# A change to a kernel

A Trainium2 kernel in raw Bass. Each change is traced through the code before it is run; then its result is given, and at the end why.

## The inputs

From the reference program:

~~~python
D_MODEL = 1024
BATCH = 1
SEQ = 256
DEPTH = 2
GRID_W = 64
CTX_LEN = 256
EPS = 1e-6
ROPE_BASE = 10000.0
QBLOCK = 128
N_MOD = 6
MLA_HEADS = 4
MLA_Q_RANK = 256
MLA_KV_RANK = 128
MLA_NOPE = 64
MLA_ROPE = 32
MLA_V = 64
MLA_SCALE = (MLA_NOPE + MLA_ROPE) ** -0.5
SWA_HEADS = 4
SWA_KV_HEADS = 2
SWA_HEAD_DIM = 64
SWA_WINDOW = 128
SWA_SCALE = SWA_HEAD_DIM ** -0.5
DIFF_HEADS = 4
DIFF_QK = 32
DIFF_V = 64
DIFF_SCALE = DIFF_QK ** -0.5
POOL_WINDOWS = (2, 4, 8, 16)
POOL_GROUP = 64
MIX_A = MLA_HEADS * MLA_V
MIX_B = SWA_HEADS * SWA_HEAD_DIM
MIX_C = DIFF_HEADS * DIFF_V
MIX_D = len(POOL_WINDOWS) * POOL_GROUP
D_MIX = MIX_A + MIX_B + MIX_C + MIX_D
IN_SIZES = (MLA_Q_RANK, MLA_KV_RANK, MLA_ROPE,
            SWA_HEADS * SWA_HEAD_DIM, SWA_KV_HEADS * SWA_HEAD_DIM, SWA_KV_HEADS * SWA_HEAD_DIM,
            2 * DIFF_HEADS * DIFF_QK, 2 * DIFF_HEADS * DIFF_QK, DIFF_HEADS * DIFF_V,
            MIX_D)
D_IN = sum(IN_SIZES)
N_EXPERT_GROUPS = 4
D_EXPERT = 512
def setup_inputs(seed: int = 0) -> dict:
    key = jax.random.key(seed)
    ks = jax.random.split(key, 24)
    f32 = jnp.float32
    def nrm(k, shape, scale):
        return jax.random.normal(k, shape, f32) * scale
    return {
        "x": nrm(ks[0], (BATCH, SEQ, D_MODEL), 1.0),
        "c": nrm(ks[1], (BATCH, D_MODEL), 1.0),
        "ctx": nrm(ks[2], (BATCH, CTX_LEN, D_MODEL), 1.0),
        "c_ctx": nrm(ks[3], (D_MODEL,), 1.0),
        "ada_w": nrm(ks[4], (DEPTH, D_MODEL, N_MOD * D_MODEL), 0.5 * D_MODEL ** -0.5),
        "ada_b": nrm(ks[5], (DEPTH, N_MOD * D_MODEL), 0.02),
        "norm_g": 1.0 + nrm(ks[6], (DEPTH, 4, D_MODEL), 0.05),
        "w_in": nrm(ks[7], (DEPTH, D_MODEL, D_IN), D_MODEL ** -0.5),
        "mla_q_gain": 1.0 + nrm(ks[8], (DEPTH, MLA_Q_RANK), 0.05),
        "mla_kv_gain": 1.0 + nrm(ks[9], (DEPTH, MLA_KV_RANK), 0.05),
        "mla_w_uq": nrm(ks[10], (DEPTH, MLA_Q_RANK, MLA_HEADS * (MLA_NOPE + MLA_ROPE)), MLA_Q_RANK ** -0.5),
        "mla_w_ukv": nrm(ks[11], (DEPTH, MLA_KV_RANK, MLA_HEADS * (MLA_NOPE + MLA_V)), MLA_KV_RANK ** -0.5),
        "swa_sink": nrm(ks[12], (DEPTH, SWA_HEADS), 0.5),
        "diff_lambda": nrm(ks[13], (DEPTH, 4, DIFF_QK), 0.1),
        "diff_subln": 1.0 + nrm(ks[14], (DEPTH, DIFF_V), 0.05),
        "pool_w": nrm(ks[15], (DEPTH, len(POOL_WINDOWS), POOL_GROUP, POOL_GROUP), POOL_GROUP ** -0.5),
        "pool_scale": 1.0 + nrm(ks[16], (DEPTH, MIX_D), 0.1),
        "w_out": nrm(ks[17], (DEPTH, D_MIX, D_MODEL), D_MIX ** -0.5),
        "router_gw": nrm(ks[18], (DEPTH, D_MODEL, N_EXPERT_GROUPS), D_MODEL ** -0.5),
        "router_gb": nrm(ks[19], (DEPTH, N_EXPERT_GROUPS), 0.01),
        "router_ew": nrm(ks[20], (DEPTH, D_MODEL, N_EXPERTS), D_MODEL ** -0.5),
        "router_eb": nrm(ks[21], (DEPTH, N_EXPERTS), 0.01),
        "exp_w_gu": nrm(ks[22], (DEPTH, N_EXPERTS, D_MODEL, 2 * D_EXPERT), D_MODEL ** -0.5),
        "exp_w_down": nrm(ks[23], (DEPTH, N_EXPERTS, D_EXPERT, D_MODEL), D_EXPERT ** -0.5),
    }
def setup_inputs(seed=0):
    import zlib
    import numpy as np
    out = dict(_drawn_inputs(seed))
    spreads = {}
    factors = {'mla_kv_gain': 8.0,
     'swa_sink': 64.0,
     'router_gb': 3.499,
     'diff_subln': 5.161,
     'router_eb': 5.585}
    for name, (base, spread) in spreads.items():
        noise = np.random.default_rng([zlib.crc32(name.encode()), seed]).standard_normal(out[name].shape)
        drawn = base * np.exp(spread * noise) if base else spread * noise
        out[name] = jnp.asarray(drawn.astype(out[name].dtype))
    for name, factor in factors.items():
        out[name] = (out[name] * factor).astype(out[name].dtype)
    return out
~~~

## The kernel

This version passes the check below. Parts that the changes do not touch are left out, as marked.

~~~python
import concourse.bass as bass
from concourse import mybir
from contextlib import ExitStack
import numpy as np
F32 = mybir.dt.float32
BF16 = mybir.dt.bfloat16
I32 = mybir.dt.int32
ALU = mybir.AluOpType
ACT = mybir.ActivationFunctionType
AX = mybir.AxisListType
ds = bass.ds
P = 128
D = 1024
KD = D // P
SEQ = 256
NTOK = 512
# ... lines 17 to 29 left out
MAXBLK = (2 * NTOK + N_EXP * (BLK - 1)) // BLK
# ... lines 31 to 38 left out
def constants():
    cols, parts = 0, []
    def put(name, a):
# ... lines 42 to 46 left out
        parts.append(full)
# ... lines 48 to 69 left out
    CST["soon"] = (0, cols)
    for name, dim, a, b in (("mla", MLA_ROPE, MLA_NOPE, MLA_QK), ("swa", SWA_D, 0, P), ("diff", DIFF_QK, 0, P)):
        put("rot_" + name, rot(dim, a, b))
        c, s = rope(dim, a, b)
        put("cos_" + name, c)
        put("sin_" + name, s)
    t = np.arange(SEQ)
    inv_count = np.zeros((P, 2, SEQ), np.float32)
    for g, w in enumerate((2, 4, 8, 16)):
        cnt = np.minimum(t - w // 2 + w, SEQ) - np.maximum(t - w // 2, 0)
        inv_count[64 * (g % 2):64 * (g % 2) + 64, g // 2] = 1.0 / cnt
    put("inv_count", inv_count.reshape(P, -1))
    put("before", np.triu(np.ones((P, P)), 1))
    q, k = np.arange(P)[:, None], np.arange(SEQ)[None]
    put("band", np.concatenate([np.where(np.abs(k - q - P * i) <= SWA_WINDOW, 0.0, NEG) for i in range(2)], 1))
    put("more", np.tile(BLK * np.arange(1, 8) + 1, (P, 1)))
    put("count", np.tile(np.arange(BLK), (P, 1)))
    put("token", np.arange(P)[:, None] + P * np.arange(4)[None])
    put("first", np.tile(4.0 - np.arange(4), (P, 1)))
    half = (np.arange(P) // DIFF_QK) % 2
    put("parity", np.stack([1 - half, half], 1))
    return np.concatenate(parts, 1)
CONSTANTS = constants()
# ... lines 93 to 99 stand in the diff
        return self.sems[name]
    def mark(self, family, *keys, by=1):
        self.count[family] = self.count.get(family, 0) + by
        for key in keys:
            assert key not in self.where, key
            self.where[key] = (family, self.count[family])
        return self.sem(family), by
    def name(self, family, key):
        self.where[key] = (family, self.count[family])
    def at(self, *key):
        if self.known is None:
            return self.sem("unknown"), 1
        family, n = self.known.where[key]
# ... lines 113 to 123 stand in the diff
        M = Marks(nc, ctx, known)
        mark, at, sem = M.mark, M.at, M.sem
        def sb(name, shape, dt=F32):
            return ctx.enter_context(nc.sbuf_tensor(name, shape, dt))
        def scratch(name, shape, dt=F32):
            return nc.dram_tensor(name, shape, dt, kind="Internal").ap()
        h_rows = [scratch(f"h_rows{L}", (NTOK if L == 0 else SEQ, D)) for L in range(DEPTH)]
        y_rows = scratch("y_rows", (BLK * (MAXBLK + 1), D))
        EXP_W = 12 * D
        W = [sb(f"weights{i}", [P, EXP_W]) for i in range(2)]
        w_gu = [W[i][:, 0:8 * D].rearrange("p (k c h n) -> p k h c n", k=KD, c=2, h=2) for i in range(2)]
        w_gu_in = [W[i][:, 0:8 * D].rearrange("p (k n) -> p k n", k=KD) for i in range(2)]
        w_dn = [W[i][:, 8 * D:12 * D].rearrange("p (k n) -> p k n", k=4) for i in range(2)]
        stage = [W[i // 3][:, i % 3 * 4 * D:(i % 3 + 1) * 4 * D] for i in range(6)]
        xT = sb("xT", [P, KD, NTOK])
        hT = sb("hT", [P, KD, NTOK])
        R1 = sb("R1", [P, 4 * D])
        rows = R1[:, :].rearrange("p (t d) -> p t d", t=4)
        oT = R1[:, :].rearrange("p (k t) -> p k t", k=KD)
        mixT = hT
        def part(region, lo, n, s=None, **kw):
            a = region[:, lo:lo + n]
            return a.rearrange(s, **kw) if s else a
        places = {}
        o = 0
        for name, n, s, kw in (("qa", 4 * NTOK, "p (h t) -> p h t", dict(h=4)), ("ka", 4 * NTOK, "p (h t) -> p h t", dict(h=4)),
                               ("bq", 2 * NTOK, "p (h t) -> p h t", dict(h=2)), ("bk", NTOK, None, {}),
                               ("dq", 4 * NTOK, "p (j v t) -> p j v t", dict(j=2, v=2)),
                               ("dk", 2 * NTOK, "p (h t) -> p h t", dict(h=2)), ("va", 4 * 256, "p (t c) -> p t c", dict(t=4)),
                               ("bv", 4 * P, "p (t c) -> p t c", dict(t=4)), ("dv", 4 * 256, "p (t c) -> p t c", dict(t=4)),
                               ("dg", 2 * NTOK, "p (j t) -> p j t", dict(j=2))):
# ... lines 155 to 158 left out
        prob = [part(R1, i * NTOK, NTOK) for i in range(4)]
        probT = [part(R1, (4 + i) * NTOK, NTOK, "p (k q) -> p k q", k=4) for i in range(2)]
        rope_c = [part(R1, 6 * NTOK + i * SEQ, SEQ) for i in range(2)]
        rope_s = [part(R1, 7 * NTOK + i * SEQ, SEQ) for i in range(2)]
# ... lines 163 to 168 left out
        lat = sb("lat", [P, 4 * NTOK])
        cq = part(lat, 0, 2 * NTOK, "p (j t) -> p j t", j=2)
        ckv = part(lat, 2 * NTOK, NTOK)
        kr = part(lat, 3 * NTOK, NTOK)
# ... lines 173 to 181 left out
        sq = [sb(f"sq{i}", [P, NTOK]) for i in range(2)]
        rstd = sb("rstd", [P, NTOK])
# ... lines 184 to 198 left out
        ada_sb = sb("ada_sb", [P, 512])
# ... lines 200 to 203 left out
        dl = sb("dl", [P, DEPTH, 4, DIFF_QK])
        dlp = sb("dlp", [P, DEPTH, 2, DIFF_QK])
        dls = sb("dls", [P, DEPTH * 2])
        neg_lam = sb("neg_lam", [P, DEPTH])
        subln = sb("subln", [P, DEPTH, 64])
        st = sb("st", [P, 8, 8])
        dstat = sb("dstat", [P, 4, 16])
        lg = sb("lg", [P, 4, 20])
        rs = sb("rs", [P, 40, 4])
        r4 = sb("r4", [P, 10, 4, 4])
        r16 = sb("r16", [P, 6, 4, 16])
        cmp7 = sb("cmp7", [P, 16, 7])
        e16 = sb("e16", [P, 5, 16])
        spos = sb("spos", [P, 2, 4], I32)
        spos_t = sb("spos_t", [P, 2, 2, 4], I32)
        spos_f = sb("spos_f", [P, 2, 2, 4])
        chosen = sb("chosen", [P, 5, 16])
        place_hot = part(lat, 0, 8 * BLK, "p (i s) -> p i s", i=8)
        block_id = part(lat, 8 * BLK, 8 * COLS, "p (i b) -> p i b", i=8)
        lgT = part(lat, 2 * NTOK, NTOK)
        zeros = sb("zeros", [P, D // 2])
        slots = sb("slots", [BLK, COLS], I32)
        slot_col = sb("slot_col", [BLK, 2], I32)
# ... lines 227 to 233 stand in the diff
        ident = C("ident")
        inv_count = C("inv_count").rearrange("p (j t) -> p j t", j=2)
        def gain(L, i, k):
            return vecT[:, L * 32 + i * 8 + k:L * 32 + i * 8 + k + 1]
        def q_tokens(L):
            return NTOK if L == 0 else SEQ
        def streams(lo, hi):
            return [(s, s * SEQ, (s + 1) * SEQ) for s in range(lo // SEQ, hi // SEQ)]
        def spans(L, w):
            return [(0, NTOK)] if (L, w) == (0, 1) else streams_of(NTOK if w == 1 else q_tokens(L))
        def streams_of(n):
            return [(lo, lo + SEQ) for lo in range(0, n, SEQ)]
        def out_plan(L):
            plan = []
            for n, span in enumerate(streams_of(q_tokens(L))):
                before = {3: [("norm", plan_span)], 5: [("h", plan_span)], 6: [("logits", plan_span)]} if n else {}
                for m in range(KD):
                    plan += before.get(m, [])
                    plan.append(("out", span, m))
                    if m:
                        plan.append(("sum", span, m - 1))
                plan += [("sum", span, KD - 1), ("add", span)]
                plan_span = span
            return plan + [("norm", plan_span), ("h", plan_span), ("logits", plan_span)]
        KINDS = ("mla", "swa", "diff")
        def units(L):
            return [(kind, qt, h) for kind in KINDS for qt in range(q_tokens(L) // P) for h in range(HEADS)]
# ... lines 261 to 265 left out
        for L in range(DEPTH):
# ... lines 267 to 273 left out
        for i in range(4):
            items.append(("ada", 0, i))
        for i in range(4):
            items.append(("in", 0, i))
        items += [("ada", 0, i) for i in range(4, 12)] + [("ada", 1, i) for i in range(12)]
        items += [("out", 0, i) for i in range(2)]
        n_stage0 = len(items)
        items += [("in", 1, i) for i in range(4)] + [("out", 1, i) for i in range(2)]
        item_no = {it: n for n, it in enumerate(items)}
        buffers = [0, 1, 2, 5, 3, 4] + [3 + (n + 2) % 3 for n in range(n_stage0 - 6)] + [n % 3 for n in range(len(items) - n_stage0)]
        def stage_source(it):
            kind, L, i = it
            if kind == "ada":
                r, kk = i // 4, i % 4
                return A["ada_w"][L].rearrange("(p k) n -> p k n", k=KD)[:, 2 * kk:2 * kk + 2, r * 2048:(r + 1) * 2048]
            if kind == "in":
                a, b = IN_CHUNKS[i]
                return A["w_in"][L].rearrange("(k p) n -> p k n", p=P)[:, :, a:b]
            return A["w_out"][L].rearrange("(k p) n -> p k n", p=P)[:, :, i * 512:(i + 1) * 512]
        def staged(it):
            kind, L, i = it
            b = stage[buffers[item_no[it]]]
            if kind == "ada":
                return b.rearrange("p (k g n) -> p k g n", k=2, g=4)
            n = IN_CHUNKS[i][1] - IN_CHUNKS[i][0] if kind == "in" else 512
            return b[:, 0:KD * n].rearrange("p (k n) -> p k n", k=KD)
        def ada_plan(L):
            return [it for it in items if it[0] == "ada" and item_no[it] >= 8] if L == 0 else []
# ... lines 302 to 319 stand in the diff
            def ada_item(S, it):
# ... lines 321 to 328 stand in the diff
                    for g in range(4):
                        mm = nc.tensor.matmul(psum[32 * g:32 * g + 32, B_ADA, :], silu_c[:, k, :], w[:, k2, g, :],
                                              start=(k == 0), stop=(k == 7), skip_group_check=True)
# ... lines 332 to 338 stand in the diff
            def norm(S, L, w, span):
                for k in range(KD):
                    square_part(S, (L, w, span), k, KD, sq[k % 2][:, 0:span[1] - span[0]])
            def project(L):
                S, nq = f"pe_in{L}", q_tokens(L)
                def tile(name, w, t, lo, hi):
                    col, _ = TILES[name]
                    m, p0 = (MLA_ROPE, MLA_NOPE) if name == "kr" else (P, 0)
                    for k in range(KD):
                        if name in ("cq0", "ckv"):
                            span = [s for s in spans(L, 1) if s[0] <= lo < s[1]][0]
                            pe.wait_ge(*at("h", L, 1, span, k))
                        if name in ("bq0", "bq1"):
                            for b in range(2):
                                c0 = b * P + int(name[2]) * 64
                                mm = nc.tensor.matmul(t[64 * b:64 * b + 64, lo:hi], w[:, k, c0:c0 + 64], hT[:, k, lo:hi],
                                                      start=(k == 0), stop=(k == KD - 1), skip_group_check=True)
                        else:
                            mm = nc.tensor.matmul(t[p0:p0 + m, lo:hi], w[:, k, col:col + m], hT[:, k, lo:hi],
                                                  start=(k == 0), stop=(k == KD - 1))
                    return mm
                for c, names in enumerate((("cq0", "cq1", "ckv", "kr"), ("bk", "bv", "bq0", "bq1"),
                                           ("dq0", "dk0", "dq1", "dk1"), ("dv0", "dv1", "u0", "u1"))):
                    it = ("in", L, c)
                    pe.wait_ge(*at("staged", item_no[it]))
                    w = staged(it)
# ... lines 365 to 371 stand in the diff
                            for name in ("ckv", "kr"):
                                mm = tile(name, w, t[name], lo, lo + SEQ)
                                if lo:
                                    used = [("used", item_no[it])] if name == "kr" else []
                                    mm.then_inc(*mark(S, ("filled", name, L), *used))
                        continue
                    for name in names:
                        t = take(name, L)
                        if name in VALUES:
                            width, tts = VALUES[name]
                            col = (C_BV - C_BQ) if name == "bv" else 0
                            for i, tt in enumerate(tts):
                                for k in range(KD):
                                    mm = nc.tensor.matmul(t[:, i * width:(i + 1) * width], hT[:, k, tt * P:(tt + 1) * P],
                                                          w[:, k, col:col + width], start=(k == 0), stop=(k == KD - 1))
                        else:
                            mm = tile(name, w, t, 0, NTOK if TILES[name][1] else nq)
                        used = [("used", item_no[it])] if name == names[-1] else []
                        mm.then_inc(*mark(S, ("filled", name, L), *used))
                        if name == "bk":
                            for j in range(2):
                                square_part(S, ("cq", L), j, 2, sq[j][:, 0:nq])
                        if name == "bq1":
                            square_part(S, ("ckv", L), 0, 1, sq[0][:, :])
            def rotate(S, L, name, x, kind, lo, hi):
                pe.wait_ge(*at("tile", L, name))
                t = take("rot", L, name)
# ... lines 399 to 401 left out
            def latent_projections(L):
# ... lines 403 to 409 left out
                for h in range(HEADS):
                    t = take("qa", L, h)
                    for j in range(2):
                        mm = nc.tensor.matmul(t[0:MLA_QK, 0:nq], w_uq[:, j, h * MLA_QK:(h + 1) * MLA_QK], cq[:, j, 0:nq],
                                              start=(j == 0), stop=(j == 1))
                    mm.then_inc(*mark(S, ("filled", "qa", L, h)))
                pe.wait_ge(*at("ckvn", L))
                for h in range(HEADS):
                    t = take("ka", L, h)
                    nc.tensor.matmul(t[0:MLA_NOPE, :], w_ukv[:, h * P:h * P + MLA_NOPE], ckv, start=True, stop=True)\
                        .then_inc(*mark(S, ("filled", "ka", L, h)))
                wv = w_ukv[:, :].rearrange("p (h c) -> p h c", h=HEADS)[:, :, MLA_NOPE:P]
                for j in range(2):
                    t = take("va", L, j)
                    for i in range(2):
                        tt = 2 * j + i
                        mm = nc.tensor.matmul(t[:, i * 256:(i + 1) * 256], ckv[:, tt * P:(tt + 1) * P], wv,
                                              start=True, stop=True)
                    mm.then_inc(*mark(S, ("filled", "va", L, j)))
                for name in ("qa0", "qa1", "qa2", "qa3", "dq0", "dk0", "dq1", "dk1"):
                    x, kind, lo, hi = ROPES[L][name]
                    rotate(S, L, name, x, kind, lo, hi)
            def mix(L):
# ... lines 433 to 438 stand in the diff
                    keys, qs = slice(NTOK - nk, NTOK), slice(qt * P, (qt + 1) * P)
                    if kind == "mla":
                        if qt == 0:
# ... lines 442 to 454 stand in the diff
                            nc.tensor.matmul(t[:, 0:SEQ], ident16[:, :], band[:, qt * SEQ:(qt + 1) * SEQ], start=False, stop=True)
                        mm = nc.tensor.matmul(t[:, nk - SEQ:nk], bqs[L][lo:lo + 64, h % 2, qs], bks[L][lo:lo + 64, SEQ:NTOK],
                                              start=True, stop=True)
                        mm.then_inc(*mark(S, ("filled", "s", L, u, 0)))
                    else:
                        if qt == 0 and h == 0:
                            pe.wait_ge(*at("dq_split", L, 1))
# ... lines 462 to 474 stand in the diff
                def values(u):
                    kind, qt, h = U[u]
                    n, k0 = (4, 0) if qt < 2 else (2, 2)
# ... lines 478 to 484 stand in the diff
                        mm = nc.tensor.matmul(t[:, 0:64], probT[u % 2][:, i, :], v, start=(i == 0), stop=(i == n - 1))
                    mm.then_inc(*mark(S, ("filled", "o", L, u)))
# ... lines 487 to 493 stand in the diff
                        mm.then_inc(*mark(S, ("filled", "mT", L, kind, j)))
                per = len(U) // 3
                for i in range(len(U) + 3):
                    if i < len(U):
                        scores(i)
                    if 2 <= i < len(U) + 2:
                        turn(i - 2)
                    if i >= 3:
                        values(i - 3)
                    if i in (per + 7, 2 * per + 7):
                        merge(KINDS[(i - 7) // per - 1])
                    while done < len(ada) and done * len(U) <= i * len(ada):
                        ada_item(S, ada[done])
                        _, la, ia = ada[done]
                        done += 1
                        if ia % 4 == 1 and (la, ia) != (0, 5):
                            ada_turn(S, *((la, ia // 4 - 1) if ia // 4 else (la - 1, 2)))
                if ada:
                    ada_turn(S, 1, 2)
                for j in range(2):
                    pe.wait_ge(*at("dg", L, j))
                    t = take("pool", L, j)
                    nc.tensor.matmul(t[:, 0:nq], w_pool[:, j, :], dgs[L][:, j, 0:nq], start=True, stop=True)\
                        .then_inc(*mark(S, ("filled", "pool", L, j)))
                merge("diff")
            def project_out(L):
# ... lines 520 to 522 left out
                for i, (what, span, *rest) in enumerate(out_plan(L)):
                    lo, hi = span
                    if what == "out":
# ... lines 526 to 530 left out
                        t = take("oT", L, lo, m)
# ... lines 532 to 541 left out
                    elif what == "logits":
                        pe.wait_ge(*at("small_w", L))
                        t = take("lgT", L, lo)
# ... lines 545 to 548 left out
            def route(L):
                S, nt = f"pe_route{L}", q_tokens(L) // P
                pe.wait_ge(*at("lgT", L))
                t = take("lg", L)
# ... lines 553 to 555 left out
                for tt in range(nt):
                    for half in range(2):
                        t = take("hr", L, tt, half)
# ... lines 559 to 561 left out
                if L == DEPTH - 1:
                    for tt in range(nt):
                        for half in range(2):
                            t = take("xr", tt, half)
                            for i in range(4):
                                mm = nc.tensor.transpose(t[:, i * P:(i + 1) * P], xT[:, 4 * half + i, tt * P:(tt + 1) * P], ident)
                            mm.then_inc(*mark(S, ("filled", "xr", tt, half)))
                pe.wait_ge(*at("chosen", L))
                t = take("rk", L)
                nc.tensor.matmul(t[:, 0:(nt + 1) * 16], C("before"), chosen[:, 4 - nt:5, :], start=True, stop=False)
                for i in range(nt):
                    mm = nc.tensor.matmul(t[:, (i + 1) * 16:(nt + 1) * 16], ones[:, :],
                                          chosen[:, 4 - nt + i, :].unsqueeze(1).to_broadcast([P, nt - i, 16]),
                                          start=False, stop=(i == nt - 1))
                mm.then_inc(*mark(S, ("filled", "rk", L)))
                pe.wait_ge(*at("slot_hot", L))
                t = take("st", L)
                for i in range(2 * nt):
                    mm = nc.tensor.matmul(t[0:BLK, 0:COLS], place_hot[:, i, :], block_id[:, i, :], start=(i == 0), stop=(i == 2 * nt - 1))
                mm.then_inc(*mark(S, ("filled", "st", L)))
                if L == DEPTH - 1:
                    for half in range(2):
                        pe.wait_ge(*at("diagonal", half))
                        t = take("amp_row", half)
# ... lines 586 to 593 stand in the diff
                act_turned, actT_ready, y_done = sem(f"act_turned{L}"), sem(f"actT_ready{L}"), sem(f"y_done{L}")
                def turn_x(g):
                    pe.wait_ge(x_rows, g + 1)
                    pe.sem_inc(sem("pe_hold"), 1)
                    for k in range(KD):
                        mm = nc.tensor.transpose(xt_ps[:, k * BLK:(k + 1) * BLK], xg[:, k * P:(k + 1) * P], ident[0:BLK, 0:BLK])
                    mm.then_inc(x_turned, 1)
                def gate_up(g, place):
                    pe.wait_ge(x_ready, g + 1)
                    for k in range(KD):
                        for j in range(2):
                            mm = nc.tensor.matmul(gu_ps[64 * j:64 * j + 64, :], xgT[:, k, :], w_gu[place][:, k, j, :, :],
                                                  start=(k == 0), stop=(k == KD - 1), skip_group_check=True)
                    mm.then_inc(gu_done, 1)
                def turn_act(g):
                    pe.wait_ge(act_ready, g + 1)
                    for c in range(2):
                        mm = nc.tensor.transpose(at_ps[:, c * P:(c + 1) * P], act_rows[:, c * P:(c + 1) * P], ident)
                    mm.then_inc(act_turned, 1)
                def down(g, place):
                    pe.wait_ge(actT_ready, g + 1)
                    for kk in range(4):
                        for j in range(2):
                            mm = nc.tensor.matmul(y_ps[64 * j:64 * j + 64, :],
                                                  actT[:, kk % 2, (kk // 2) * 64:(kk // 2) * 64 + 64],
                                                  w_dn[place][:, kk, j * 512:(j + 1) * 512],
                                                  start=(kk == 0), stop=(kk == 3), skip_group_check=True)
# ... lines 621 to 652 left out
            def turn_combined(S, L, span):
                lo, hi = span
                for tt in range(lo // P, hi // P):
                    pe.wait_ge(*at("y_norm", L, tt))
                for kk in range(KD // 2):
                    t = take("yT", L, lo, kk)
                    for i in range(2):
                        for tt in range(2):
                            mm = nc.tensor.transpose(t[:, (2 * i + tt) * P:(2 * i + tt + 1) * P],
                                                     ya[lo // P + tt][:, (2 * kk + i) * P:(2 * kk + i + 1) * P], ident)
                    mm.then_inc(*mark(S, ("filled", "yT", L, lo, kk)))
            S0 = "pe_start"
            for key in (("soon",), ("ones",), ("vec_rows",)):
                pe.wait_ge(*at(*key))
            t = take("vec")
            nc.tensor.transpose(t[:, 0:74], vec_rows[0:74, :], ident[0:74, 0:74])
            nc.tensor.transpose(t[:, P:P + 96], bias_rows[0:96, :], ident[0:96, 0:96])\
                .then_inc(*mark(S0, ("filled", "vec")))
            pe.wait_ge(*at("x_rows"))
            for k in range(KD):
                t = take("x0", k)
                for tt in range(4):
                    mm = nc.tensor.transpose(t[:, tt * P:(tt + 1) * P], rows[:, tt, k * P:(k + 1) * P], ident)
                mm.then_inc(*mark(S0, ("filled", "x0", k)))
            pe.wait_ge(*at("silu_c"))
            ada_item(S0 + "_ada0", ("ada", 0, 0))
            norm(S0 + "_norm", 0, 1, (0, NTOK))
            for i in range(1, 4):
                ada_item(S0 + "_ada", ("ada", 0, i))
            ada_turn(S0 + "_turn", 0, 0)
            for L in range(DEPTH):
                if L:
# ... lines 685 to 690 stand in the diff
                project_out(L)
                route(L)
                experts(L)
        def read(eng, *job):
            eng.wait_ge(*at("filled", *job))
            return psum[:, M.bank(*job), :]
        @block.scalar
        def _(act):
            a = nc.scalar.activation
            squared = {}
            def square(S, tag, k, src, n, buf):
                if buf in squared:
                    act.wait_ge(*at("sq_used", *squared[buf]))
                squared[buf] = (tag, k)
                a(sq[buf][:, 0:n], src, ACT.Square).then_inc(*mark(S, ("sq", tag, k)))
            def finish_rstd(S, tag, last, span, width, free, bank=B_SUM):
                lo, hi = span
                act.wait_ge(*at("sq_used", tag, last))
                if free:
                    act.wait_ge(*at(*free))
                a(rstd[:, lo:hi], psum[:, bank, 0:hi - lo], ACT.Ln, scale=1.0 / width, bias=C("eps"))\
                    .then_inc(*mark(S, ("sum_read", tag)))
                act.wait_ge(*at("sum_read", tag))
                a(rstd[:, lo:hi], rstd[:, lo:hi], ACT.Exp, scale=-0.5).then_inc(*mark(S, ("rstd", tag)))
            def norm(L, w, span, free):
# ... lines 716 to 724 left out
                finish_rstd(S, (L, w, span), KD - 1, span, D, free, B_ADA if w == 2 else B_SUM)
# ... lines 726 to 735 left out
            def copy(S, dst, job, n=NTOK, lo=0, hi=P, scale=1.0, keys=()):
                src = read(act, *job)[lo:hi, 0:n]
                a(dst, src, ACT.Copy, scale=scale).then_inc(*mark(S, ("read", *job), *keys))
            def project(L):
# ... lines 740 to 749 left out
                square(S, ("ckv", L), 0, ckv, NTOK, 0)
# ... lines 751 to 753 left out
                finish_rstd(S, ("ckv", L), 0, (0, NTOK), 128, ("cqn", L))
# ... lines 755 to 778 left out
            def mix(L):
                S = f"act_mix{L}"
                U, nq = units(L), q_tokens(L)
                per = len(U) // 3
                def softmax(u):
                    kind, qt, h = U[u]
                    nk = NTOK if qt < 2 else SEQ
                    act.wait_ge(*at("nmax", L, u))
                    if u >= 3:
                        act.wait_ge(*at("filled", "pT", L, u - 3))
# ... lines 789 to 793 left out
                    for v in range(2 if kind == "diff" else 1):
                        if v == 1 and U[u - 1][0] == "diff":
                            act.wait_ge(*at("prob", L, u - 1))
                        a((prob[u % 3] if v == 0 else prob[3])[:, 0:nk], read(act, "s", L, u, v)[:, 0:nk], ACT.Exp,
                          bias=s_[:, v:v + 1], accum_out=s_[:, 2 + v:3 + v])\
                            .then_inc(*mark(S, ("read", "s", L, u, v), *([("prob", L, u)] if kind != "diff" else [])))
                    if kind == "swa":
                        a(s_[:, 4:5], neg_sink[:, L * 4 + h:L * 4 + h + 1], ACT.Exp, scale=-1.0, bias=s_[:, 0:1])\
                            .then_inc(*mark(S, ("sink", L, u)))
                def probs_out(u):
                    kind, qt, h = U[u]
                    n = 4 if qt < 2 else 2
                    src = read(act, "pT", L, u)
                    if u >= 2:
                        act.wait_ge(*at("filled", "o", L, u - 2))
                    a(probT[u % 2][:, 0:n, :], src[:, 0:n * P].rearrange("p (k q) -> p k q", k=n), ACT.Copy)\
                        .then_inc(*mark(S, ("read", "pT", L, u), ("probT", L, u)))
                def merge(kind):
                    for j in range(2):
                        copy(S, mixT[:, 2 * KINDS.index(kind) + j, 0:nq], ("mT", L, kind, j), nq,
                             keys=[("mixT", L)] if kind == "diff" and j else [])
                for i in range(len(U) + 2):
                    if i < len(U):
                        softmax(i)
                    if i >= 2:
                        probs_out(i - 2)
                    if i in (per + 8, 2 * per + 8):
                        merge(KINDS[(i - 8) // per - 1])
                for j in range(2):
                    src = read(act, "pool", L, j)
                    a(mixT[:, 6 + j, 0:nq], src[:, 0:nq], ACT.Copy, scale=vecT[:, 70 + 2 * L + j:71 + 2 * L + j])\
                        .then_inc(*mark(S, ("read", "pool", L, j)))
                act.wait_ge(*at("dsum", L))
                q = nq // P
                a(dstat[:, 0:q, 4:8], dstat[:, 0:q, 0:4], ACT.Ln, scale=1.0 / 64, bias=C("eps")).then_inc(*mark(S, ("dln", L)))
                act.wait_ge(*at("dln", L))
                a(dstat[:, 0:q, 8:12], dstat[:, 0:q, 4:8], ACT.Exp, scale=-0.5).then_inc(*mark(S, ("drstd", L)))
                merge("diff")
            def project_out(L):
                S = f"act_out{L}"
                act.wait_ge(*at("amp", L, 1))
                for what, span, *rest in out_plan(L):
                    lo, hi = span
                    if what == "sum":
                        m, = rest
                        src = read(act, "oT", L, lo, m)[:, 0:SEQ]
                        square(S, ("o", L, span), m, src, SEQ, m % 2)
                        a(oT[:, m, lo:hi], src, ACT.Copy, scale=amp[L][:, 1, m, lo // SEQ:lo // SEQ + 1])\
                            .then_inc(*mark(S, ("read", "oT", L, lo, m)))
                    elif what == "add":
                        finish_rstd(S, ("o", L, span), KD - 1, span, D, ("ckvn", L))
                    elif what == "norm":
                        norm(L, 2, span, ("x_t", L, span, KD - 1))
                    elif what == "h":
# ... lines 848 to 867 left out
            def experts(L):
# ... lines 869 to 871 left out
                def silu(g):
                    act.wait_ge(gu_done, g + 1)
                    a(silu_g, psum[:, 1, 0:256], ACT.Silu).then_inc(silu_ready, 1)
                def actT_out(g):
                    act.wait_ge(act_turned, g + 1)
                    a(actT[:, :, :].rearrange("p c s -> p (c s)"), psum[:, 2, 0:256], ACT.Copy).then_inc(actT_ready, 1)
                def y_out(n, par):
                    act.wait_ge(y_done, n)
                    act.wait_ge(sem(f"y_stored{par}{L}"), ((n + 1) >> 1) * 32)
                    a(y_sb[par], psum[:, 3, :], ACT.Copy).then_inc(y_copied, 1)
# ... lines 882 to 936 left out
            def rest_of_loads():
                with nc.allow_non_contiguous_dma(reason="small vectors"):
# ... lines 939 to 942 left out
                    for L in range(DEPTH):
# ... lines 944 to 948 left out
                        M.name("dma_rows", ("rows", L))
# ... lines 950 to 976 left out
        def _(v):
# ... lines 978 to 985 left out
            def ada_rows(S, L, r):
                v.wait_ge(*at("used", item_no[("ada", L, 4 * r + 3)]))
                if (L, r) != (0, 0):
                    v.wait_ge(*at("filled", "adaT", *((L, r - 1) if r else (L - 1, 2))))
                nc.vector.tensor_copy(ada_sb[:, :], psum[:, B_ADA, :]).then_inc(*mark(S, ("ada_sb", L, r)))
            def ada_columns(S, L, r):
                t = read(v, "adaT", L, r).rearrange("p (q g c) -> p q g c", q=4, g=4)
# ... lines 993 to 996 left out
                ins.then_inc(*mark(S, ("read", "adaT", L, r)))
                v.wait_ge(*at("read", "adaT", L, r))
# ... lines 999 to 1008 left out
            def rope(S, L, name):
                x, kind, lo, hi = ROPES[L][name]
                i = len(roped) % 2
                roped.append((L, name))
# ... lines 1013 to 1037 left out
            def mix(L):
                S = f"v_mix{L}"
                U, nq = units(L), q_tokens(L)
                per = len(U) // 3
                ada = ada_plan(L)
                def maxima(u):
                    kind, qt, h = U[u]
                    nk = NTOK if qt < 2 else SEQ
# ... lines 1046 to 1057 left out
                def weigh(u):
                    kind, qt, h = U[u]
                    nk = NTOK if qt < 2 else SEQ
# ... lines 1061 to 1074 left out
                def outputs(u):
                    kind, qt, h = U[u]
                    o_ = om[KINDS.index(kind) % 2]
                    keys = [("om", L, kind)] if u % per == per - 1 and kind != "diff" else []
                    if kind == "diff" and u % per == 0:
                        v.wait_ge(*at("filled", "mT", L, "mla", 1))
# ... lines 1081 to 1105 left out
                v.wait_ge(*at("filled", "mT", L, "swa", 1))
# ... lines 1107 to 1133 left out
            def route(L):
# ... lines 1135 to 1205 left out
                for which in range(2):
                    w = slice(which * nt, (which + 1) * nt)
                    tt_(place_hot[:, w, :], spos_f[:, 0, which, 0:nt].unsqueeze(2).to_broadcast([P, nt, BLK]),
                        C("count")[:, 0:BLK].unsqueeze(1).to_broadcast([P, nt, BLK]), ALU.is_equal)
                    step(tt_(block_id[:, w, :], spos_f[:, 1, which, 0:nt].unsqueeze(2).to_broadcast([P, nt, COLS]),
                             C("count")[:, 0:COLS].unsqueeze(1).to_broadcast([P, nt, COLS]), ALU.is_equal))
# ... lines 1212 to 1214 left out
                nc.vector.tensor_copy(slots[:, :], t[0:BLK, 0:COLS]).then_inc(*mark(S, ("read", "st", L), ("slots", L)))
# ... lines 1216 to 1221 left out
            def experts(L):
                x_turned, x_ready = sem(f"x_turned{L}"), sem(f"x_ready{L}")
                silu_ready, act_ready = sem(f"silu_ready{L}"), sem(f"act_ready{L}")
                def x_out():
                    return nc.vector.tensor_copy(xgT[:, :, :].rearrange("p k s -> p (k s)"), psum[:, 0, :]).then_inc(x_ready, 1)
# ... lines 1227 to 1229 left out
                with v.Fori(0, (total + 1) >> 1) as pair:
                    for par in range(2):
                        g = pair * 2 + par
                        v.wait_ge(silu_ready, g + 1)
                        tt_(act_rows, silu_g, psum[:, 1, 256:512], ALU.mult).then_inc(act_ready, 1)
# ... lines 1235 to 1304 left out
            nc.vector.tensor_copy(ada_bT[:, :], t[:, P:P + 96]).then_inc(*mark(S0, ("read", "vec")))
# ... lines 1306 to 1312 left out
            norm(0, 1, (0, NTOK))
# ... lines 1314 to 1328 left out
        def _(g_):
            gt = nc.gpsimd.tensor_tensor
            def cosines(L):
                S = f"g_rope{L}"
                order = ["kr", "bk", "bq0", "bq1", "qa0", "qa1", "qa2", "qa3", "dq0", "dk0", "dq1", "dk1"]
                for n, name in enumerate(order):
                    x, kind, lo, hi = ROPES[L][name]
                    g_.wait_ge(*at("tile", L, name))
                    if n:
                        g_.wait_ge(*at("x_cos", L, order[n - 1]))
                    if n >= 2:
                        g_.wait_ge(*at("roped", L, order[n - 2]))
# ... lines 1341 to 1427 left out
        def _(sp):
# ... lines 1429 to 1449 left out
            for L in range(DEPTH):
# ... lines 1451 to 1462 left out
                sp.wait_ge(*at("filled", "mT", L, "diff", 1))
# ... lines 1464 to 1480 left out
        return M
# ... lines 1482 to 1501 left out
~~~

## The check

Each version is built for the chip and then run in the instruction-level simulator with its race detector on. The run must end, and the outputs must be finite and agree with the reference within bounds. A version can fail by a data race, a semaphore race, a deadlock, NaN or inf, wrong values, a read of memory that it has not written, or a refusal by the build. The simulator fills memory that was never written with NaN and refuses most reads of bytes that still belong to an earlier tile.

## Change 1, to the kernel above

~~~diff
--- before.py
+++ after.py
@@ -93,7 +93,7 @@
 class Marks:
     def __init__(self, nc, ctx, known):
         self.nc, self.ctx, self.known = nc, ctx, known
-        self.sems, self.count, self.where, self.bank_of, self.order = {}, {}, {}, {}, []
+        self.sems, self.count, self.where, self.bank_of = {}, {}, {}, {}
     def sem(self, name):
         if name not in self.sems:
             self.sems[name] = self.ctx.enter_context(self.nc.semaphore(name))
@@ -113,11 +113,6 @@
         return self.sem(family), n
     def bank(self, *job):
         return (self.known or self).bank_of.get(job, 0)
-    def take(self, n_ring, *job):
-        n = len(self.order)
-        self.order.append(job)
-        self.bank_of[job] = n % n_ring
-        return n % n_ring, self.order[n - n_ring] if n >= n_ring else None
 def hybrid_block(nc, A, out, known=None):
     ctx = ExitStack()
     with ctx:
@@ -227,7 +222,7 @@
         tabs = [sb(f"tab{L}", [P, 64], I32) for L in range(DEPTH)]
         T_NB, T_START, T_CUM, T_TOTAL = 0, 16, 32, 48
         psum = ctx.enter_context(nc.psum_tensor("psum", [P, 8, 512], F32))
-        RING, B_SUM, B_ADA = 6, 6, 7
+        RING, B_SUM, B_ADA = range(6), 6, 7
         def C(name, rows_=P):
             a, b = CST[name]
             return cst[0:rows_, a:b]
@@ -302,18 +297,22 @@
         block = ctx.enter_context(nc.Block())
         @block.tensor
         def _(pe):
-            def take(*job):
-                b, before = M.take(RING, *job)
-                if before is not None:
-                    pe.wait_ge(*at("read", *before))
-                return psum[:, b, :]
-            sums = {B_SUM: [], B_ADA: []}
+            last_read = {}
+            taken = {}
+            def reuse(bank, key):
+                if bank in last_read:
+                    pe.wait_ge(*at(*last_read[bank]))
+                last_read[bank] = key
+                taken[bank] = len(M.where) + len(taken) / 10
+            def take(*job, banks=RING):
+                bank = min(banks, key=lambda x: taken.get(x, -1))
+                reuse(bank, ("read",) + job)
+                M.bank_of[job] = bank
+                return psum[:, bank, :]
             def square_part(S, tag, k, count, src):
                 bank = B_ADA if tag[:2] in ((0, 2), (1, 2)) else B_SUM
                 if k == 0:
-                    if sums[bank]:
-                        pe.wait_ge(*at("sum_read", sums[bank][-1]))
-                    sums[bank].append(tag)
+                    reuse(bank, ("sum_read", tag))
                 pe.wait_ge(*at("sq", tag, k))
                 nc.tensor.matmul(psum[:, bank, 0:src.shape[1]], ones[:, :], src, start=(k == 0), stop=(k == count - 1))\
                     .then_inc(*mark(S, ("sq_used", tag, k)))
@@ -321,8 +320,8 @@
                 _, L, i = it
                 pe.wait_ge(*at("staged", item_no[it]))
                 r, kk = i // 4, i % 4
-                if kk == 0 and (L, r) != (0, 0):
-                    pe.wait_ge(*at("ada_sb", *((L, r - 1) if r else (L - 1, 2))))
+                if kk == 0:
+                    reuse(B_ADA, ("ada_sb", L, r))
                 w = staged(it)
                 for k2 in range(2):
                     k = 2 * kk + k2
@@ -332,7 +331,7 @@
                 mm.then_inc(*mark(S, ("used", item_no[it])))
             def ada_turn(S, L, r):
                 pe.wait_ge(*at("ada_sb", L, r))
-                t = take("adaT", L, r)
+                t = take("adaT", L, r, banks=(4, 5))
                 for q in range(4):
                     mm = nc.tensor.transpose(t[:, q * P:(q + 1) * P], ada_sb[:, q * P:(q + 1) * P], ident)
                 mm.then_inc(*mark(S, ("filled", "adaT", L, r)))
@@ -365,7 +364,6 @@
                     if c == 0 and L:
                         for name in ("cq0", "cq1"):
                             tile(name, w, take(name, L), 0, SEQ).then_inc(*mark(S, ("filled", name, L)))
-                        turn_combined(S, L - 1, (SEQ, NTOK))
                         norm(S, L, 1, (SEQ, NTOK))
                         t = {name: take(name, L) for name in ("ckv", "kr")}
                         for lo in (0, SEQ):
@@ -433,6 +431,7 @@
                 S = f"pe_mix{L}"
                 U, nq = units(L), q_tokens(L)
                 ada, done = ada_plan(L), 0
+                s_banks, p_banks, o_banks = (0, 1, 2, 3), (4, 5), ((B_SUM, B_ADA) if L else (B_SUM,))
                 def scores(u):
                     kind, qt, h = U[u]
                     nk = NTOK if qt < 2 else SEQ
@@ -442,13 +441,13 @@
                             pe.wait_ge(*at("roped", L, f"qa{h}"))
                             pe.wait_ge(*at("ka", L, h))
                             pe.wait_ge(*at("kr_out", L, h))
-                        t = take("s", L, u, 0)
+                        t = take("s", L, u, 0, banks=s_banks)
                         nc.tensor.matmul(t[:, 0:nk], qas[L][0:MLA_QK, h, qs], kas[L][0:MLA_QK, h, keys], start=True, stop=True)\
                             .then_inc(*mark(S, ("filled", "s", L, u, 0)))
                     elif kind == "swa":
                         if qt == 0 and h == 0:
                             pe.wait_ge(*at("roped", L, "bq1"))
-                        t = take("s", L, u, 0)
+                        t = take("s", L, u, 0, banks=s_banks)
                         lo, local = 64 * (h // 2), qt < 2
                         if local:
                             nc.tensor.matmul(t[:, 0:SEQ], bqs[L][lo:lo + 64, h % 2, qs], bks[L][lo:lo + 64, 0:SEQ], start=True, stop=False)
@@ -462,13 +461,13 @@
                             pe.wait_ge(*at("roped", L, "dk1"))
                         j, lo = h // 2, 64 * (h % 2)
                         for v in range(2):
-                            t = take("s", L, u, v)
+                            t = take("s", L, u, v, banks=s_banks)
                             nc.tensor.matmul(t[:, 0:nk], dqs[L][lo:lo + 64, j, v, qs], dks[L][lo:lo + 64, j, keys],
                                              start=True, stop=True).then_inc(*mark(S, ("filled", "s", L, u, v)))
                 def turn(u):
                     kind, qt, h = U[u]
                     pe.wait_ge(*at("prob", L, u))
-                    t = take("pT", L, u)
+                    t = take("pT", L, u, banks=p_banks)
                     for i in range(4 if qt < 2 else 2):
                         mm = nc.tensor.transpose(t[:, i * P:(i + 1) * P], prob[u % 3][:, i * P:(i + 1) * P], ident)
                     mm.then_inc(*mark(S, ("filled", "pT", L, u)))
@@ -478,7 +477,7 @@
                     pe.wait_ge(*at("probT", L, u))
                     if qt == 0 and h == 0:
                         pe.wait_ge(*at("v", L, kind))
-                    t = take("o", L, u)
+                    t = take("o", L, u, banks=o_banks)
                     for i in range(n):
                         v = {"mla": vas[L][:, k0 + i, h * 64:h * 64 + 64], "diff": dvs[L][:, k0 + i, h * 64:h * 64 + 64],
                              "swa": bvs[L][:, k0 + i, (h // 2) * 64:(h // 2) * 64 + 64]}[kind]
@@ -487,7 +486,7 @@
                 def merge(kind):
                     pe.wait_ge(*at("om", L, kind))
                     for j in range(2):
-                        t = take("mT", L, kind, j)
+                        t = take("mT", L, kind, j, banks=p_banks)
                         for qt in range(nq // P):
                             mm = nc.tensor.transpose(t[:, qt * P:(qt + 1) * P],
                                                      om[KINDS.index(kind) % 2][:, qt, j * P:(j + 1) * P], ident)
@@ -586,8 +585,8 @@
                         nc.tensor.matmul(t, ones[:, :], sq[half][:, :], start=True, stop=True)\
                             .then_inc(*mark(S, ("filled", "amp_row", half)))
             def experts(L):
-                for job in M.order[-RING:]:
-                    pe.wait_ge(*at("read", *job))
+                for bank in range(4):
+                    pe.wait_ge(*at(*last_read[bank]))
                 xt_ps, gu_ps, at_ps, y_ps = (psum[:, b, :] for b in range(4))
                 x_rows, x_turned, x_ready = sem(f"x_rows{L}"), sem(f"x_turned{L}"), sem(f"x_ready{L}")
                 gu_done, act_ready = sem(f"gu_done{L}"), sem(f"act_ready{L}")
@@ -685,6 +684,7 @@
                     pe.wait_ge(*at("banks_out", L - 1))
                     turn_combined("pe_comb", L - 1, (0, SEQ))
                     norm("pe_norm", L, 1, (0, SEQ))
+                    turn_combined("pe_comb1", L - 1, (SEQ, NTOK))
                 project(L)
                 latent_projections(L)
                 mix(L)
~~~

### Trace

1. Inventory, in the diff's order.
   - `Marks`: `order` and `take` go. `bank_of` stays and is now filled by the PE's own `take`.
   - `RING` becomes `range(6)`. `B_SUM` is 6 and `B_ADA` is 7, unchanged.
   - New `reuse(bank, key)` waits for `last_read[bank]`. New `take(*job, banks=RING)` picks the least recently taken bank of a set.
   - `square_part` and `ada_item` go through `reuse` for banks 6 and 7.
   - `ada_turn` takes from (4, 5).
   - In `project`, `turn_combined(S, L - 1, (SEQ, NTOK))` is removed. It reappears before `project(L)` under family `pe_comb1`.
   - In `mix`: scores use 0 to 3, `pT` uses (4, 5), `o` uses 6 (and 7 in layer 1), and `mT` uses (4, 5).
   - `experts` waits on `last_read` of banks 0 to 3 only.

2. Does the least-recent choice work? `taken[bank] = len(M.where) + len(taken) / 10` never falls as marks are added. Two takes with no mark between them, `ckv` and `kr`, may get equal numbers, but the first then holds the maximum and the second take picks another bank. Every choice comes from the PE program alone, and `bank()` looks the job up by name. The allocator is consistent.

3. Is a bank shared by sums and jobs protected? For layer 0, `o` takes bank 6. `reuse` waits for the last `sum_read` and records `("read","o",L,u)`, and the later `square_part(("o",L,span),...)` at k = 0 waits for that read. For bank 7, `ada_item` at kk = 0 waits for the previous `ada_sb` key, as the old line did. In layer 1, bank 7 last held a `(0, 2, span)` sum, whose `sum_read` is the recorded key. Overwrites are guarded.

4. `experts` writes banks 0 to 3, and each of those has its last reader waited for. In the printed lines banks 4 and 5 are not touched by expert matmuls. The next layer's takes see pre-expert keys, but `pe.wait_ge(*at("banks_out", L - 1))` stands ahead of them. What marks `banks_out` is in a left-out line.

5. The price of small sets is that a take from (4, 5) now waits after two takes of that set instead of six. Could a reader be queued behind something the waiting PE has yet to produce? Banks 4 and 5 have three users, so run layer 0: `len(U)` = 3·4·4 = 48, `per` = 16.
   - First trips: i = 2 turns unit 0 into bank 4 or 5, and i = 3 turns unit 1 into the other (or waits for its last reader).
   - At i = 4, `turn(2)` waits for `("read","pT",0,0)`. ACT marks that in `probs_out(0)`, in its trip 2 after `softmax(2)`, which needs `nmax` of unit 2 from scores issued at PE trip 2.
   - So plain `pT` alternation moves.

6. Now `ada_turn`. The plan has 8 + 12 = 20 items, issued while `done * 48 <= i * 20`. Item index 9, `("ada",1,1)`, needs i ≥ 21.6, so it falls at i = 22 and calls `ada_turn(S, 0, 2)`. Call the bank of `pT` 20 X. `adaT` (0,2) then takes Y, after `read pT` 19. The vector engine's position for `ada_columns` is left out, so its timing cannot be closed here. No later finding depends on it.

7. PE trip i = 23 = per + 7:
   - `scores(23)`, then `turn(21)` takes X after `read pT` 20, then `values(20)`.
   - `merge("mla")`, since (23 − 7)//16 − 1 = 0, waits for `om`. Units 0 to 15 had their values issued by trip 18.
   - `take("mT",0,"mla",0)` gets Y, after `read adaT`.
   - `take("mT",0,"mla",1)` gets X, after `read pT` 21. ACT does that in its trip 23: `softmax(23)`, then `probs_out(21)`. Scores 23 were issued earlier in this PE trip, so it is reachable.
   - No ada item is due, because 10·48 = 480 > 460.
   - Both banks 4 and 5 now hold `mT` data whose only reader is ACT's `copy`, which marks `("read","mT",0,"mla",j)`.

8. PE trip i = 24: `scores(24)`, then `turn(22)`. Its `take("pT", L, u, banks=p_banks)` picks Y, the older. `reuse` issues a wait for `("read","mT",0,"mla",0)` before any transpose of unit 22. So `filled pT 22` cannot be incremented until ACT has copied `mT` 0.

9. Where does ACT copy it? The ACT loop reads `softmax(i)`, then `probs_out(i - 2)`, then `if i in (per + 8, 2 * per + 8): merge(...)`. The first merge is at i = 24. Ahead of it in that trip is `probs_out(22)`, which begins `src = read(act, "pT", L, u)`, an `act.wait_ge(*at("filled","pT",0,22))`. The wait sits in ACT's own stream, so the merge copy behind it is never issued.

10. The cycle closes: PE waits for the `mT` 0 read, which lies behind ACT's wait for `pT` 22, which lies behind the PE's wait. Could another path break it? `mT` is read only by ACT's `copy` in the printed lines, and bank choice is limited to (4, 5), so an idle bank among 0 to 3 cannot help. If the ada or `mT` order swapped X and Y, both banks would still hold `mT`, so the same wait results. The old six-slot ring gave `pT` 22 the second take after `mT` 1. It waited for a job before the merge, so that order ran.

11. The moved `turn_combined` makes the PE wait for `y_norm` of tokens 2 and 3 before layer 1's `cq0`. Whether vector or ACT reads `cq0` before producing them is in left-out lines. It comes after the layer 0 stall in any case. `pe_comb1` is incremented only by the PE, so no mixed increments appear.

12. Weighing: overwrites look guarded, and no earlier race or illegal operand shows. The circular wait in layer 0 at unit 22 is independent of timing and is met before any output exists. The left-out vector placements could only stall the kernel earlier, with the same kind of failure. The forecast is a hang between TensorE and ScalarE at the first merge.

Verdict before the run: it deadlocks (chance of passing: 3 in 100).

### Result

The version deadlocked.

~~~text
DeadlockException: Deadlock detected!
simulate(): machine quiescent with 15 timeline(s) still parked — deadlock:
  Core 0: PE waits for ACT, ACT waits for PE.
  The program has branches, so an instruction said to be still to come may never run.
  Core 0: PE is stuck at I-871 (Matmult, kernel.py:472): act_mix0 (Sem126) is 56 and must be >= 58. ACT I-3671 (Activation, kernel.py:809) would add 1, but comes 1 instruction after I-3670, where ACT is stuck; 81 more instructions would add to it.
  Core 0: ACT is stuck at I-3670 (EventSemaphore, just before kernel.py:809): pe_mix0 (Sem125) is 82 and must be >= 83. PE I-874 (Matmult, kernel.py:472) would add 1, but comes 3 instructions after I-871, where PE is stuck; 110 more instructions would add to it.
  Core 0: SP is stuck at I-7211 (DMACopy, kernel.py:1436): pe_mix0 (Sem125) is 82 and must be >= 85. PE I-874 (Matmult, kernel.py:472) would add 1, but 
~~~

## Trying a fix

Steps 8 to 10 found this. PE's 58 on act_mix0 is the first `mT` read; ACT's 56 are 34 softmax marks and 22 `probs_out`, and the missing 83 is `pT` 22. `mT` needs banks that `turn` does not use; `s_banks` gives four.

~~~diff
--- before.py
+++ after.py
@@ -487,5 +487,5 @@
                     pe.wait_ge(*at("om", L, kind))
                     for j in range(2):
-                        t = take("mT", L, kind, j, banks=p_banks)
+                        t = take("mT", L, kind, j, banks=s_banks)
                         for qt in range(nq // P):
                             mm = nc.tensor.transpose(t[:, qt * P:(qt + 1) * P],
~~~

`turn(22)` no longer waits for the merge copy. Layer 0 `scores(26)` and `scores(41)`, and layer 1 `scores(17)`, now wait for an `mT` read that ACT issues one or two trips earlier; the old ring already made scores 41 and 17 wait so. The run got past the waits for `adaT` (0,1) and (0,2). The main risk is the moved `turn_combined`: its producers stand in left-out lines, and a second stall in layer 1 may show. Chance of passing: 64 in 100.

The patched version passed the check.

The run confirms that the cycle is gone and that the moved `turn_combined` passes in the simulator; the patched version was not run on a chip. The patch cures the fault. It gives up keeping the merges out of the score banks. "`mT` needs banks that `turn` does not use" is too strong: with the PE's merge one trip later, `turn(22)` would precede the `mT` takes (not run).

## Why change 1 failed

The rule comes from the code: a take on a reused bank must not wait for a read that its reader issues only after waiting, directly or through another engine, for that take's own data or for anything that the PE issues behind it. A chip would hang too (not run), since the waits are real semaphore waits; the Trainium skill's page on debugging hangs lists unsatisfiable waits as a cause.

ACT's merge line also stood in the passing kernel. There the six-slot ring made that `pT` job wait for the read of score 23, a job ahead of the merge.

The trace in hindsight. Steps 7 to 10 decided it and hold.

Step 6 left the place of `ada_columns` open. The first run settles it for this point: the PE had passed the first `mT` take, which waits for the `adaT` read. Step 11's doubt about the moved `turn_combined` rested on left-out lines; the patched version still has that move, so it is no fault in the check. Step 4's `banks_out` marker was also left out, and the patched version shows no failure there.

To carry over. When a shared PSUM ring is split into small per-purpose sets, trace for each take which earlier job's read it now waits for, and check that the reading engine reaches that read before any wait, direct or through another engine, on the new job or on work that the taking engine issues behind it.
